# Down-projection weight splitting moved from GpSimd to VectorE, with the fourth weight sums taken one step ahead and the second-pass loads on the sync queue rescheduled

A Trainium2 kernel in raw Bass, reviewed for correctness before it was run.

## The reference

~~~python
import math
import jax, jax.numpy as jnp
from jax import lax
import numpy as np
D_MODEL = 1024
BATCH = 1
SEQ = 512
DEPTH = 1
CHUNK = 64
HEAD_DIM = 64
Q_BLOCK = 128
A_HEADS = 4
A_QK = A_HEADS * 2 * HEAD_DIM
A_WIDTH = A_HEADS * 2 * HEAD_DIM
B_HEADS = 8
B_KV_HEADS = 2
B_WINDOW_CHUNKS = 2
B_WIDTH = B_HEADS * HEAD_DIM
B_KV = B_KV_HEADS * HEAD_DIM
C_HEADS = 8
C_LEFT_CHUNKS = 8
C_WIDTH = C_HEADS * HEAD_DIM
C_MAX_REL = 256
C_REL_SIZE = C_MAX_REL + CHUNK
T5_BUCKETS = 32
T5_MAX_DIST = 128
D_FF = 2816
CONV_W = 3
N_BRANCHES = 3
EPS = 1e-6
NEG_INF = -1e30
IN_SIZES = [A_QK, A_QK, A_WIDTH, B_WIDTH, B_KV, B_KV, C_WIDTH, C_WIDTH, C_WIDTH]
IN_COLS = sum(IN_SIZES)
SPLIT_POINTS = [int(v) for v in np.cumsum(IN_SIZES)[:-1]]
kernel_name = "hybrid_gated_streaming_encoder"
def rmsnorm(x, g, eps=EPS):
    xf = x.astype(jnp.float32)
    y = xf * lax.rsqrt(jnp.mean(xf * xf, axis=-1, keepdims=True) + eps)
    return (y * g.astype(jnp.float32)).astype(x.dtype)
def t5_bucket(rel):
    nb = T5_BUCKETS // 2
    max_exact = nb // 2
    ret = jnp.where(rel > 0, nb, 0)
    n = jnp.abs(rel)
    nf = jnp.maximum(n, 1).astype(jnp.float32)
    large = max_exact + (jnp.log(nf / max_exact) / math.log(T5_MAX_DIST / max_exact)
                         * (nb - max_exact)).astype(jnp.int32)
    large = jnp.minimum(large, nb - 1)
    return ret + jnp.where(n < max_exact, n, large)
def t5_bias(table, rel):
    return jnp.moveaxis(table[t5_bucket(rel)], -1, 0).astype(jnp.float32)
def diff_attention(q, k, v, t5_tab, lam, lam_init, subln_g):
    seq = q.shape[1]
    scale = HEAD_DIM ** -0.5
    outs = []
    for blk in range(seq // Q_BLOCK):
        q0 = blk * Q_BLOCK
        k_len = q0 + Q_BLOCK
        s = jnp.einsum('bqhmd,bkhmd->bhmqk', q[:, q0:k_len], k[:, :k_len]).astype(jnp.float32) * scale
        q_pos = q0 + jnp.arange(Q_BLOCK)
        k_pos = jnp.arange(k_len)
        bias = t5_bias(t5_tab, k_pos[None, :] - q_pos[:, None])
        allowed = (k_pos[None, :] // CHUNK) <= (q_pos[:, None] // CHUNK)
        s = jnp.where(allowed, s + bias[None, :, None], NEG_INF)
        p = jax.nn.softmax(s, axis=-1)
        w = p[:, :, 0] - lam * p[:, :, 1]
        outs.append(jnp.einsum('bhqk,bkhe->bqhe', w.astype(v.dtype), v[:, :k_len]))
    o = jnp.concatenate(outs, axis=1)
    o = rmsnorm(o, subln_g, eps=1e-5) * (1.0 - lam_init)
    return o.reshape(o.shape[0], seq, A_WIDTH)
def sliding_window_sink_attention(q, k, v, t5_tab, sinks):
    bsz, seq = q.shape[:2]
    nc = seq // CHUNK
    rep = B_HEADS // B_KV_HEADS
    band = B_WINDOW_CHUNKS * CHUNK
    scale = HEAD_DIM ** -0.5
    qc = q.reshape(bsz, nc, CHUNK, B_KV_HEADS, rep, HEAD_DIM)
    idx = jnp.arange(nc)[:, None] + jnp.arange(B_WINDOW_CHUNKS)[None, :]
    def gather_band(t):
        tc = t.reshape(bsz, nc, CHUNK, B_KV_HEADS, HEAD_DIM)
        tp = jnp.pad(tc, ((0, 0), (B_WINDOW_CHUNKS - 1, 0), (0, 0), (0, 0), (0, 0)))
        return tp[:, idx].reshape(bsz, nc, band, B_KV_HEADS, HEAD_DIM)
    kb, vb = gather_band(k), gather_band(v)
    s = jnp.einsum('bcqgrd,bckgd->bcgrqk', qc, kb).astype(jnp.float32) * scale
    rel = jnp.arange(band)[None, :] - (B_WINDOW_CHUNKS - 1) * CHUNK - jnp.arange(CHUNK)[:, None]
    bias = t5_bias(t5_tab, rel).reshape(B_KV_HEADS, rep, CHUNK, band)
    valid = (jnp.arange(nc)[:, None] + jnp.arange(band)[None, :] // CHUNK) >= (B_WINDOW_CHUNKS - 1)
    s = jnp.where(valid[None, :, None, None, None, :], s + bias, NEG_INF)
    sink = jnp.broadcast_to(sinks.astype(jnp.float32).reshape(B_KV_HEADS, rep, 1, 1), s.shape[:-1] + (1,))
    p = jax.nn.softmax(jnp.concatenate([s, sink], axis=-1), axis=-1)[..., :band]
    o = jnp.einsum('bcgrqk,bckgd->bcqgrd', p.astype(v.dtype), vb)
    return o.reshape(bsz, seq, B_WIDTH)
def chunk_band_attention(q, k, v, rel_tab):
    bsz, seq = q.shape[:2]
    nc = seq // CHUNK
    nb = C_LEFT_CHUNKS + 1
    band = nb * CHUNK
    scale = HEAD_DIM ** -0.5
    qc = q.reshape(bsz, nc, CHUNK, C_HEADS, HEAD_DIM)
    idx = jnp.arange(nc)[:, None] + jnp.arange(nb)[None, :]
    def gather_band(t):
        tc = t.reshape(bsz, nc, CHUNK, C_HEADS, HEAD_DIM)
        tp = jnp.pad(tc, ((0, 0), (C_LEFT_CHUNKS, 0), (0, 0), (0, 0), (0, 0)))
        return tp[:, idx].reshape(bsz, nc, band, C_HEADS, HEAD_DIM)
    kb, vb = gather_band(k), gather_band(v)
    s = jnp.einsum('bcqhd,bckhd->bchqk', qc, kb).astype(jnp.float32) * scale
    rel = jnp.arange(band)[None, :] - C_LEFT_CHUNKS * CHUNK - jnp.arange(CHUNK)[:, None]
    rel_idx = jnp.clip(rel, -C_MAX_REL, CHUNK - 1) + C_MAX_REL
    bias = jnp.moveaxis(rel_tab[rel_idx], -1, 0).astype(jnp.float32)
    valid = (jnp.arange(nc)[:, None] + jnp.arange(band)[None, :] // CHUNK) >= C_LEFT_CHUNKS
    s = jnp.where(valid[None, :, None, None, :], s + bias, NEG_INF)
    p = jax.nn.softmax(s, axis=-1)
    o = jnp.einsum('bchqk,bckhd->bcqhd', p.astype(v.dtype), vb)
    return o.reshape(bsz, seq, C_WIDTH)
def conv_ffn(u, w_up, conv_w, conv_b, w_down):
    h = u @ w_up
    h = lax.conv_general_dilated(h, conv_w[:, None, :], window_strides=(1,),
                                 padding=((CONV_W - 1, 0),),
                                 dimension_numbers=('NWC', 'WIO', 'NWC'),
                                 feature_group_count=2 * D_FF) + conv_b
    gate, up = jnp.split(h, 2, axis=-1)
    return (jax.nn.gelu(gate, approximate=True) * up) @ w_down
def setup_inputs(seed: int = 0) -> dict:
    key = jax.random.key(seed)
    ks = jax.random.split(key, 24)
    def nrm(k, shape, scale):
        return jax.random.normal(k, shape, jnp.float32) * scale
    return {
        'x': nrm(ks[0], (BATCH, SEQ, D_MODEL), 1.0),
        'w_in': nrm(ks[1], (DEPTH, D_MODEL, IN_COLS), D_MODEL ** -0.5),
        'lambda_q1': nrm(ks[2], (DEPTH, HEAD_DIM), 0.1),
        'lambda_k1': nrm(ks[3], (DEPTH, HEAD_DIM), 0.1),
        'lambda_q2': nrm(ks[4], (DEPTH, HEAD_DIM), 0.1),
        'lambda_k2': nrm(ks[5], (DEPTH, HEAD_DIM), 0.1),
        'subln_g': 1.0 + nrm(ks[6], (DEPTH, 2 * HEAD_DIM), 0.02),
        't5_table': nrm(ks[7], (T5_BUCKETS, A_HEADS + B_HEADS), 0.5),
        'sinks': nrm(ks[8], (DEPTH, B_HEADS), 0.5),
        'c_rel_table': nrm(ks[9], (DEPTH, C_REL_SIZE, C_HEADS), 0.5),
        'w_proj_a': nrm(ks[10], (DEPTH, A_WIDTH, D_MODEL), A_WIDTH ** -0.5),
        'w_proj_b': nrm(ks[11], (DEPTH, B_WIDTH, D_MODEL), B_WIDTH ** -0.5),
        'w_proj_c': nrm(ks[12], (DEPTH, C_WIDTH, D_MODEL), C_WIDTH ** -0.5),
        'w_gate': nrm(ks[13], (DEPTH, D_MODEL, N_BRANCHES * D_MODEL), D_MODEL ** -0.5),
        'b_gate': nrm(ks[14], (DEPTH, N_BRANCHES * D_MODEL), 0.1),
        'w_out': nrm(ks[15], (DEPTH, D_MODEL, D_MODEL), D_MODEL ** -0.5),
        'g_pre_mix': 1.0 + nrm(ks[16], (DEPTH, D_MODEL), 0.02),
        'g_post_mix': 1.0 + nrm(ks[17], (DEPTH, D_MODEL), 0.02),
        'g_pre_ffn': 1.0 + nrm(ks[18], (DEPTH, D_MODEL), 0.02),
        'g_post_ffn': 1.0 + nrm(ks[19], (DEPTH, D_MODEL), 0.02),
        'w_ffn_up': nrm(ks[20], (DEPTH, D_MODEL, 2 * D_FF), D_MODEL ** -0.5),
        'conv_w': nrm(ks[21], (DEPTH, CONV_W, 2 * D_FF), CONV_W ** -0.5),
        'conv_b': nrm(ks[22], (DEPTH, 2 * D_FF), 0.02),
        'w_ffn_down': nrm(ks[23], (DEPTH, D_FF, D_MODEL), D_FF ** -0.5),
    }
def reference(x, w_in, lambda_q1, lambda_k1, lambda_q2, lambda_k2, subln_g, t5_table, sinks,
              c_rel_table, w_proj_a, w_proj_b, w_proj_c, w_gate, b_gate, w_out,
              g_pre_mix, g_post_mix, g_pre_ffn, g_post_ffn, w_ffn_up, conv_w, conv_b, w_ffn_down):
    bsz, seq, _ = x.shape
    h = x
    for i in range(DEPTH):
        u = rmsnorm(h, g_pre_mix[i])
        proj = u @ w_in[i]
        qa, ka, va, qb, kb, vb, qc, kc, vc = jnp.split(proj, SPLIT_POINTS, axis=-1)
        lam_init = 0.8 - 0.6 * math.exp(-0.3 * i)
        lam = (jnp.exp(jnp.sum(lambda_q1[i].astype(jnp.float32) * lambda_k1[i].astype(jnp.float32)))
               - jnp.exp(jnp.sum(lambda_q2[i].astype(jnp.float32) * lambda_k2[i].astype(jnp.float32)))
               + lam_init)
        ya = diff_attention(qa.reshape(bsz, seq, A_HEADS, 2, HEAD_DIM),
                            ka.reshape(bsz, seq, A_HEADS, 2, HEAD_DIM),
                            va.reshape(bsz, seq, A_HEADS, 2 * HEAD_DIM),
                            t5_table[:, :A_HEADS], lam, lam_init, subln_g[i])
        yb = sliding_window_sink_attention(qb.reshape(bsz, seq, B_HEADS, HEAD_DIM),
                                           kb.reshape(bsz, seq, B_KV_HEADS, HEAD_DIM),
                                           vb.reshape(bsz, seq, B_KV_HEADS, HEAD_DIM),
                                           t5_table[:, A_HEADS:], sinks[i])
        yc = chunk_band_attention(qc.reshape(bsz, seq, C_HEADS, HEAD_DIM),
                                  kc.reshape(bsz, seq, C_HEADS, HEAD_DIM),
                                  vc.reshape(bsz, seq, C_HEADS, HEAD_DIM),
                                  c_rel_table[i])
        gates = jax.nn.sigmoid(u @ w_gate[i] + b_gate[i]).reshape(bsz, seq, N_BRANCHES, D_MODEL)
        mixed = (gates[:, :, 0] * (ya @ w_proj_a[i])
                 + gates[:, :, 1] * (yb @ w_proj_b[i])
                 + gates[:, :, 2] * (yc @ w_proj_c[i]))
        h = h + rmsnorm(mixed @ w_out[i], g_post_mix[i])
        u = rmsnorm(h, g_pre_ffn[i])
        h = h + rmsnorm(conv_ffn(u, w_ffn_up[i], conv_w[i], conv_b[i], w_ffn_down[i]), g_post_ffn[i])
    return h
_drawn_inputs = setup_inputs
def setup_inputs(seed=0):
    import zlib
    import numpy as np
    out = dict(_drawn_inputs(seed))
    spreads = {}
    factors = {'subln_g': 3.289,
     'sinks': 64.0,
     'g_post_mix': 3.477,
     'g_pre_ffn': 3.493,
     'g_post_ffn': 17.39,
     'conv_b': 3.564}
    for name, (base, spread) in spreads.items():
        noise = np.random.default_rng([zlib.crc32(name.encode()), seed]).standard_normal(out[name].shape)
        drawn = base * np.exp(spread * noise) if base else spread * noise
        out[name] = __import__('jax').numpy.asarray(drawn.astype(out[name].dtype))
    for name, factor in factors.items():
        out[name] = (out[name] * factor).astype(out[name].dtype)
    return out
~~~

## The kernel before

This version passed the check below.

Parts that the change does not touch are left out, as marked.

~~~python
import concourse.bass as bass
from concourse import mybir
from contextlib import ExitStack
ALU = mybir.AluOpType
ACT = mybir.ActivationFunctionType
F32 = mybir.dt.float32
F32R = mybir.dt.float32r
P = 128
SEQ, D = 512, 1024
CHUNK = 64
KT = D // P
TT = SEQ // P
FF = 2816
FT = FF // P
A_HEADS, PAIR_HEADS = 4, 8
UNITS = 12
SLOTS = UNITS * TT
RING = 4
SLOT_CUTS = {"A": (0, 5, 11, 17, 24), "C": (0, 5, 10, 16, 24), "B": (0, 6, 11, 17, 24)}
WARM_UP = (5, 4, 20)
LO_PIECES = 4
EPS, SUB_EPS = 1e-6, 1e-5
LAM_INIT = 0.2
NEG = -1e30
LOWEST = -3.0e38
BIAS_LEN = SEQ - 1 + CHUNK
REL0 = SEQ - 1
DIAG = SEQ - P
QA, KA, VA, QB, KB, VB, QC, KC, VC = 0, 512, 1024, 1536, 2048, 2176, 2304, 2816, 3328
Y_HI, Y_LO = 0, UNITS
QK_PG, V_PG, PT_PG, K_LAST_PG = 24, 34, 38, 42
Q_LO_PG = Y_HI + 10
MIX_HI, MIX_LO = 24, 32
EARLY_PG = 6
FH = FT // 2
PASS2_PG = (0, 3, 6, 9)
JUNK_PG = 12
LAST_PAIR_AT = 6
DOWN_SLOTS = (2, 3, 0)
DOWN_ORDER = (0, 2, 3, 1)
BY_TILE, BY_PRODUCT = 4, 3
N_PAGES = 2 * FT
SC_BANK, PT_BANK, O_BANK, G_BANK = 0, 2, 4, 6
P_PAGE, YTOK_PAGE, BIAS_PAGE = 0, 2, 4
SINK_OUT = 256
T_ATT = 3 * 9 + 3 * 3 + 2
T_MIX = 4 * KT
T_OUT = KT
T_UP = 2 * FT
B_MIX = T_ATT
B_OUT = B_MIX + T_MIX
B_UP = B_OUT + T_OUT
B_DOWN = B_UP + T_UP
# ... lines 54 to 96 left out
TILES, STEPS, FINISH = attention_gemms()
QK_TILES = [t for t, (kind, _) in enumerate(TILES) if kind in "qk"]
# ... lines 99 to 108 left out
def build_encoder(nc, x, w_in, lambda_q1, lambda_k1, lambda_q2, lambda_k2, subln_g, t5_table, sinks,
# ... lines 110 to 120 left out
    h_dram = nc.dram_tensor("residual_tokens", [TT, P, D], F32, kind="Internal")
    act2_dram = nc.dram_tensor("second_tokens", [FH - 1, P, 768], F32, kind="Internal")
    bias_dram = nc.dram_tensor("bias_by_distance", [heads_all, BIAS_LEN], F32, kind="Internal")
    with ExitStack() as ctx:
        def sb(name, shape, dtype=F32):
            return ctx.enter_context(nc.sbuf_tensor(name, shape, dtype))
        def sem(name):
            return ctx.enter_context(nc.semaphore(name))
# ... lines 129 to 161 left out
        psum = ctx.enter_context(nc.psum_tensor("banks", [P, 8, 512], F32))
# ... lines 163 to 197 left out
        def pass2_parts(m):
            pair = pages[:, PASS2_PG[m % 4]:PASS2_PG[m % 4] + 3, :].rearrange("p a n -> p (a n)")
            return pair[:, 0:768], pair[:, 768:1536]
        def down_buffer(n):
            b = n % 4
            if b < 2:
                r = (2, 0)[b]
                return [w[:, r:r + 2, :].rearrange("p r n -> p (r n)") for w in (whi, wlo)]
            return [u[:, 4 * (b - 2):4 * (b - 1), :].rearrange("p k n -> p (k n)") for u in (u_hi, u_lo)]
        def down_part(n, part):
            hi, lo = down_buffer(n)
            return hi[:, 512 * part:512 * part + 512], lo[:, 512 * part:512 * part + 512]
        def down_raw(n):
            row = raw[:, DOWN_SLOTS[n % 3], :]
            return row[:, 0:512], row[:, 512:1024]
        def half_raw(n):
            return raw[:, 1, 512 * (n % 2):512 * (n % 2) + 512]
        def t2_page(k):
            if k < 5:
                return scratch[:, k, :]
# ... lines 218 to 225 left out
        def tiled(page):
            return page.rearrange("p (t n) -> p t n", n=P)
        def v_page(u, part):
            return V_PG + 2 * ((u if u < 8 else 8) % 2) + part
        def v_parts(u):
# ... lines 231 to 242 left out
        def k_page(u, m):
            return QK_PG + 5 * (u % 2) + 3 + m
        def k_shared_page(group, part):
            return (QK_PG + 2, K_LAST_PG)[group] + part
        def turn_bank(u):
# ... lines 248 to 323 left out
        conv = sem("conv")
        gelu_done = sem("gelu_done")
        act_hi = sem("act_hi")
        act_lo = sem("act_lo")
        down_done = sem("down_done")
        act_sums = sem("act_sums")
        h_stored = sem("h_stored")
        h_again = [sem(f"h_again{t}") for t in range(TT)]
        act2_stored = sem("act2_stored")
        act2_loaded = [sem(f"act2_loaded{i}") for i in range(2)]
        down_loaded = [sem(f"down_loaded{r}") for r in range(3)]
        half_loaded = [sem(f"half_loaded{r}") for r in range(2)]
        t_sums = sem("t_sums")
        t4_sums = sem("t4_sums")
        down_hi = sem("down_hi")
        down2_hi = sem("down2_hi")
        b11_lo = sem("b11_lo")
        t1_lo = sem("t1_lo")
        t2_lo = sem("t2_lo")
        t3_lo = sem("t3_lo")
        b21_lo = sem("b21_lo")
        b22_lo = sem("b22_lo")
        t4_lo = sem("t4_lo")
        act2_lo = sem("act2_lo")
        down_used = sem("down_used")
        m1_done = sem("m1_done")
        m5_first = sem("m5_first")
        m6_done = sem("m6_done")
        m7_done = sem("m7_done")
        m1_copied = sem("m1_copied")
        u2_done = sem("u2_done")
        e21_done = sem("e21_done")
        e21_back = sem("e21_back")
        c22_done = sem("c22_done")
        e12_done = sem("e12_done")
        block = ctx.enter_context(nc.Block())
        def norm_count(n, t):
            return (t + 1, 4 + 2 * t + 1, 4 + 2 * t + 2, 12 + DOWN_ORDER.index(t) + 1)[n]
        M1_BANKS, M5_BANKS, M7_BANKS, M6_BANKS = (0, 2), (1, 3), (4, 6), (5, 7)
        def y_count(u, half):
            return 4 + 4 * TT + 2 * (u - 8) + half + 1
        def y_count_c(s):
            return 4 + s - 4 * TT + 1
# ... lines 367 to 372 left out
        def y_parts(u, half):
            out = []
            bank = psum[:, O_BANK + half, :].rearrange("p (t m n) -> p t m n", t=2, m=2)[:, :, :, ::-1]
            for m in range(2):
                out.append((bank[0:CHUNK, :, m], bank[CHUNK:P, :, m], slice(CHUNK * m, CHUNK * (m + 1)),
                            slice(2 * P * half, 2 * P * (half + 1))))
            return out
        @block.sync
        def _(sp):
# ... lines 382 to 404 left out
            def by_row(t, r, src):
                load(t, r, (raw[:, r, 0:512], raw[:, r, 512:1024]), (src[:, 0:512], src[:, 512:1024]))
            def load_bias(b, head):
                pg = BIAS_PAGE + b % 4
# ... lines 409 to 467 left out
            def load_up(i):
                for j in range(2):
                    for c in range(2):
                        t = i * 4 + (B_UP + 2 * j + c)
                        ring_free(t)
                        by_k(t, (B_UP + 2 * j + c) % RING, up_v[:, :, i + (FH * j + FT * c), :])
            def store_second(i):
                sp.wait_ge(act_sums, 4 * i + 4)
                sp.dma_start(act2_dram[i], second_raw).then_inc(act2_stored, 16)
            for i in range(2):
                load_up(i)
            for t in range(TT):
                sp.wait_ge(h_done, t + 1)
                sp.dma_start(h_dram[t], x_tok[:, t, :]).then_inc(h_stored, 16)
            for i in range(2, FH):
                load_up(i)
                store_second(i - 2)
            def load_down(n):
                if n < 3:
                    ring_free(B_DOWN + n)
                elif n < FH + 3:
                    sp.wait_ge(b11_lo, n - 2)
                    sp.wait_ge(t1_lo, n - 2)
                else:
                    sp.wait_ge(b21_lo, n - FH - 2)
                    sp.wait_ge(b22_lo, n - FH - 2)
                for dst, c in zip(down_raw(n), (slice(0, 512), slice(512, 1024))):
                    sp.dma_start(dst, down_v[:, n, c]).then_inc(down_loaded[n % 3], 16)
            def load_half(n):
                if n < 2:
                    ring_free(B_DOWN + 3)
                else:
                    sp.wait_ge(t3_lo, n - 1)
                sp.dma_start(half_raw(n), down_v[:, FH + n, 512:1024]).then_inc(half_loaded[n % 2], 16)
            for n in range(3):
                load_down(n)
            load_half(0)
            load_half(1)
            store_second(FH - 2)
            def load_second(m):
                if m == 0:
                    sp.wait_ge(act2_stored, 16 * (FH - 1))
                    sp.wait_ge(h_stored, 16 * TT)
                if m >= 2:
                    sp.wait_ge(act2_lo, m - 1)
                sp.dma_start(second_again(m), act2_dram[m]).then_inc(act2_loaded[m % 2], 16)
            for n in range(2, FH):
                load_half(n)
                load_down(n + 1)
                if n >= FH - 2:
                    load_second(n - FH + 2)
            for n in range(FH + 1, FT):
                load_down(n)
                if n - FH + 1 < FH - 1:
                    load_second(n - FH + 1)
                if n == FT - 2:
                    sp.wait_ge(t4_lo, 7)
                    for t in (0, 1):
                        sp.dma_start(x_tok[:, t, :], h_dram[t]).then_inc(h_again[t], 16)
                    sp.dma_start(g_post_2, g_post_ffn[0].partition_broadcast(P)).then_inc(gain_ffn_loaded, 16)
            sp.wait_ge(act2_lo, FH - 1)
            for t in (2, 3):
                sp.dma_start(x_tok[:, t, :], h_dram[t]).then_inc(h_again[t], 16)
            for i, t in enumerate(DOWN_ORDER[:-1]):
                sp.wait_ge(h_done, TT + i + 1)
                sp.dma_start(out_rows[t], x_tok[:, t, :]).then_inc(stored, 16)
            for h in range(2):
                sp.wait_ge(h_done, 2 * TT + h)
                c = slice(h * D // 2, (h + 1) * D // 2)
                sp.dma_start(out_rows[DOWN_ORDER[-1]][:, c], x_tok[:, DOWN_ORDER[-1], c]).then_inc(stored, 16)
            sp.wait_ge(stored, 16 * (TT + 1))
        @block.gpsimd
        def _(pool):
            pool.memset(ident[:], 0.0).then_inc(ident_zero, 1)
            pool.memset(minus_half[:], -0.5).then_inc(ident_zero, 1)
            pool.wait_ge(ident_zero, 1)
            pool.affine_select(out=ident[:], in_=ident[:], compare_op=ALU.not_equal, fill=1.0, base=0,
                               pattern=[[-1, P]], channel_multiplier=1).then_inc(ident_done, 1)
            pool.wait_ge(ident_zero, 2)
            def w_lo(t, r):
                pool.wait_ge(w_hi_done, t + 1)
                for i in range(LO_PIECES):
                    c = slice(1024 // LO_PIECES * i, 1024 // LO_PIECES * (i + 1))
                    last = pool.tensor_tensor(wlo[:, r, c], raw[:, r, c], whi[:, r, c].bitcast(F32), ALU.subtract)
                last.then_inc(w_lo_done, 1)
            def w_lo_early(t, pieces=slice(0, LO_PIECES)):
                pool.wait_ge(w_hi_done, t + 1)
                hi, lo = split_tile(t)
                for i in range(LO_PIECES)[pieces]:
                    c = slice(1024 // LO_PIECES * i, 1024 // LO_PIECES * (i + 1))
                    last = pool.tensor_tensor(lo[:, c], raw[:, t % RING, c], hi[:, c].bitcast(F32), ALU.subtract)
                if pieces.stop == LO_PIECES:
                    last.then_inc(w_lo_done, 1)
# ... lines 561 to 609 left out
                    pool.memset(scratch[0:CHUNK, BIAS_PAGE + 2 * h:BIAS_PAGE + 2 * h + 2, DIAG - CHUNK:DIAG], NEG)\
                        .then_inc(mask_b_done, 1)
                    pool.wait_ge(mask_b_done, h + 1)
            for t in range(RING):
                if split_slot(T_ATT + t) == SLOTS:
                    w_lo(T_ATT + t, (T_ATT + t) % RING)
            with pool.Fori(0, (B_UP - B_MIX - RING) // 4, 1) as i:
                for j in range(4):
                    w_lo(i * 4 + (B_MIX + RING + j), (B_MIX + RING + j) % RING)
            for t in range(TT):
                if t == 0:
                    w_lo_early(B_UP)
                rstd(1, t)
                if t < TT - 1:
                    w_lo_early(B_UP + 1 + t, slice(0, LO_PIECES // 2))
                rstd(2, t)
                if t < TT - 1:
                    w_lo_early(B_UP + 1 + t, slice(LO_PIECES // 2, LO_PIECES))
            with pool.Fori(0, (T_UP - RING) // 4, 1) as i:
                for j in range(4):
                    w_lo(i * 4 + (B_UP + RING + j), (B_UP + RING + j) % RING)
            def in_halves(lo, src, hi):
                for c in (slice(0, 256), slice(256, 512)):
                    last = pool.tensor_tensor(lo[:, c], src[:, c], hi[:, c].bitcast(F32), ALU.subtract)
                return last
            for n in range(FH):
                pool.wait_ge(down_hi, 4 * n + 1)
                hi, lo = down_part(n, 0)
                in_halves(lo, down_raw(n)[0], hi).then_inc(b11_lo, 1)
            for m in range(FH):
                hi, lo = down_part(FH + m, 1)
                pool.wait_ge(down2_hi, 3 * m + 1)
                in_halves(lo, down_raw(FH + m)[1], hi).then_inc(b22_lo, 1)
            for t in DOWN_ORDER[:-1]:
                rstd(3, t)
            t, c = DOWN_ORDER[-1], norm_count(3, DOWN_ORDER[-1])
            ms = norm_ms[:, 3, t:t + 1]
            pool.wait_ge(squares, c)
            pool.tensor_scalar(ms, norm_ss[:, 3, t:t + 1], 1.0 / D, EPS, ALU.mult, ALU.add).then_inc(mean_done, 1)
            pool.wait_ge(squares, c + 1)
            pool.wait_ge(mean_done, c)
            pool.tensor_scalar(last_ss[:], last_ss[:], 1.0 / D, ms, ALU.mult, ALU.add).then_inc(mean_done, 1)
            pool.wait_ge(mean_done, c + 1)
            pool.tensor_tensor(norm_rstd[:, 3, t:t + 1], last_ss[:], minus_half[:, 0:1], ALU.pow)\
                .then_inc(rstd_done, 1)
        @block.scalar
        def _(act):
            def w_hi(t, r, n):
                act.wait_ge(raw_loaded[r], 32 * (n + 1))
                act.copy(whi[:, r, :], raw[:, r, :]).then_inc(w_hi_done, 1)
            def w_hi_at(t):
                if t >= RING:
                    act.wait_ge(tile_used, t - RING + 1)
                w_hi(t, t % RING, t // RING)
# ... lines 664 to 845 left out
            def w_hi_early(t):
                act.wait_ge(raw_loaded[t % RING], 32 * (t // RING + 1))
                act.copy(split_tile(t)[0], raw[:, t % RING, :]).then_inc(w_hi_done, 1)
            for t in range(B_UP, B_UP + RING - 1):
                w_hi_early(t)
# ... lines 851 to 872 left out
            def ffn_unit(f, i, j, more=True):
                first = B_UP + 2 * j
                fc = (0 if i is None else i) + FH * j
                for c in range(2):
# ... lines 877 to 881 left out
                    act.activation(wide[:, 4 + 2 * j + c, :], psum[:, 2 * j + c, :], ACT.Identity,
                                   scale=cols[:, 88:132][:, ds(fc + FT * c)],
                                   bias=cols[:, 132:176][:, ds(fc + FT * c)]).then_inc(taps, 1)
                    if more:
                        w_hi(t, (first + c) % RING, n + 1)
# ... lines 887 to 907 left out
            def split_first(n):
                buffer_free(n)
                act.wait_ge(down_loaded[n % 3], 32 * (n // 3 + 1))
                act.copy(down_part(n, 0)[0], down_raw(n)[0]).then_inc(down_hi, 1)
                act.wait_ge(t_sums, 3 * n + 2)
                act.copy(down_part(n, 1)[0], down_raw(n)[1]).then_inc(down_hi, 1)
                act.copy(down_part(n, 3)[0], half_raw(n)).then_inc(down_hi, 1)
                act.wait_ge(t_sums, 3 * n + 3)
                act.copy(down_part(n, 2)[0], t2_page(n)).then_inc(down_hi, 1)
            def split_second(m):
                n = FH + m
                buffer_free(n)
                act.wait_ge(down_loaded[n % 3], 32 * (n // 3 + 1))
                act.copy(down_buffer(n)[0][:, 0:1024], raw[:, DOWN_SLOTS[n % 3], :]).then_inc(down2_hi, 1)
                act.wait_ge(t4_sums, m + 1)
                act.copy(down_part(n, 2)[0], t2_page(m)).then_inc(down2_hi, 1)
                if m < FH - 1:
                    act.wait_ge(act2_loaded[m % 2], 16 * (m // 2 + 1))
                act.copy(pass2_parts(m)[0], second_again(m)).then_inc(down2_hi, 1)
            ffn_unit(2 * FH - 2, FH - 1, 0, False)
            split_first(0)
# ... lines 929 to 953 left out
        def _(dve):
# ... lines 955 to 959 left out
            def u_low(t, done):
                dve.wait_ge(u_hi_done, done + t + 1)
                cols_t = slice(t * P, (t + 1) * P)
                dve.tensor_tensor(u_lo[:, :, cols_t], turned_tokens(t, done),
                                  u_hi[:, :, cols_t].bitcast(F32), sub).then_inc(u_lo_done, 1)
            dve.memset(ones_row, 1.0).then_inc(ones_set, 1)
            dve.memset(pages[CHUNK:P, QK_PG + 2:QK_PG + 8:5, :].bitcast(F32), 0.0).then_inc(q_lo_cleared, 1)
# ... lines 967 to 973 left out
            def tables():
# ... lines 975 to 990 left out
                dve.wait_ge(lam_exps, 1)
                dve.tensor_tensor(lam_dif[:], lam_exp[:, 1:2], lam_exp[:, 0:1], sub).then_inc(lam_done, 1)
                dve.wait_ge(lam_done, 1)
                dve.tensor_scalar(neg_lam[:], lam_dif[:], -LAM_INIT, None, ALU.add).then_inc(lam_done, 1)
# ... lines 995 to 1033 left out
            def probs_low(s):
# ... lines 1035 to 1038 left out
                if branch(u) != "B":
                    n = P * len(blocks)
                    dve.tensor_tensor(pages[:, PT_PG + 2:PT_PG + 2 + maps, 0:n], psum[:, PT_BANK:PT_BANK + maps, 0:n],
                                      pages[:, PT_PG:PT_PG + maps, 0:n].bitcast(F32), sub).then_inc(probs_lo, 1)
                else:
                    for b, (_, p0, nk) in enumerate(blocks):
# ... lines 1045 to 1049 left out
            def y_low_a(u):
                dve.wait_ge(y_hi, u + 1)
                hi, lo = tiled(pages[:, Y_HI + u, :].bitcast(F32)), tiled(pages[:, Y_LO + u, :])
                dve.scalar_tensor_tensor(out=lo, in0=turned_rows(turn_bank(u + 1)), scalar=sub_col[:],
                                         in1=hi, op0=ALU.mult, op1=sub).then_inc(y_lo, 1)
            def y_low(s):
                u, qt = divmod(s, TT)
                dve.wait_ge(y_hi, y_count(u, qt // 2))
                rest = v_feat[:, 0:2 * P].rearrange("p (t n) -> p t n", t=2)
                for _, by_v_lo, rows, to in y_parts(u, qt // 2):
                    hi = pages[rows, Y_HI + u, to].rearrange("p (t n) -> p t n", t=2)
                    dve.tensor_tensor(rest[rows], by_v_lo, hi.bitcast(F32), sub).then_inc(y_rest, 1)
                dve.wait_ge(y_rest, 2 * (y_count(u, qt // 2) - 4 - 4 * TT))
                for by_v_hi, _, rows, to in y_parts(u, qt // 2):
# ... lines 1064 to 1162 left out
            for s in range(SLOTS):
# ... lines 1164 to 1172 left out
                if qt == 0 and u <= 8:
                    dve.wait_ge(v_hi, u + 1)
                    dve.tensor_tensor(v_parts(u)[1], turned_v(u), v_parts(u)[0].bitcast(F32), sub).then_inc(v_lo, 1)
                if qt == 2 and 1 <= u <= 4:
                    y_low_a(u - 1)
# ... lines 1178 to 1182 left out
            def mix_unit(m, i, j):
# ... lines 1184 to 1200 left out
                dve.tensor_tensor(pages[:, m + MIX_LO, :], scratch[:, 6 + j, :], pages[:, m + MIX_HI, :].bitcast(F32),
                                  sub).then_inc(mix_lo, 1)
            for j in range(2):
                mix_unit(j, None, j)
# ... lines 1205 to 1212 left out
            def residual(n, t, src, count, parts=1):
                dve.wait_ge(scaled, count)
                dve.wait_ge(rstd_done, norm_count(n, t))
                for i in range(parts):
                    c = slice(i * D // parts, (i + 1) * D // parts)
                    dve.scalar_tensor_tensor(out=x_tok[:, t, c], in0=src[:, c], scalar=norm_rstd[:, n, t:t + 1],
                                             in1=x_tok[:, t, c], op0=ALU.mult, op1=ALU.add).then_inc(h_done, 1)
# ... lines 1220 to 1243 left out
            def ffn_taps(f, i, j):
                for c in range(2):
                    y = wide[:, 4 + 2 * j + c, :]
                    dve.wait_ge(taps, f * 2 + (c + 1))
                    for back in (1, 2):
                        if back == 2:
                            dve.wait_ge(conv, f * 5 + (2 * c + 1))
                        tap = cols[:, 44 * (2 - back):44 * (3 - back)]
                        fc = (0 if i is None else i) + (FH * j + FT * c)
                        tap = tap[:, fc:fc + 1] if isinstance(fc, int) else tap[:, bass.ds(fc, 1)]
                        dve.scalar_tensor_tensor(out=y[:, back:SEQ], in0=psum[:, 2 * j + c, 0:SEQ - back], scalar=tap,
# ... lines 1255 to 1259 left out
            def token_sums(i):
                a11, a21, a12, a22 = (src[:, c] for src in (first_tokens, second_raw)
                                      for c in (slice(0, 256), slice(256, 512)))
                s1, s2, s4 = mixed_sums[:, 0:256], mixed_sums[:, 256:512], second_raw[:, 512:768]
                dve.wait_ge(conv, i * 10 + 10)
                dve.tensor_tensor(s1, a21, a22, ALU.add).then_inc(act_sums, 1)
                dve.tensor_tensor(a21, a11, a21, sub).then_inc(act_sums, 1)
                dve.wait_ge(act_sums, i * 4 + 1)
                dve.tensor_tensor(s2, s1, a11, sub).then_inc(act_sums, 1)
                dve.wait_ge(act_sums, i * 4 + 3)
                dve.tensor_tensor(s4, a12, s2, sub).then_inc(act_sums, 1)
                for part, src in enumerate((first_tokens, mixed_sums)):
                    dve.wait_ge(act_hi, i * 2 + (part + 1))
                    dve.tensor_tensor(pages[:, i * 4 + (2 * part + 1), :], src,
                                      pages[:, i * 4 + 2 * part, :].bitcast(F32), sub).then_inc(act_lo, 1)
            def ffn_pair(i):
                k = 0 if i is None else i
                ffn_taps(k * 2, i, 0)
                ffn_product(k * 2, 0, first_tokens)
                ffn_taps(k * 2 + 1, i, 1)
                if i is not None:
                    dve.wait_ge(act2_stored, i * 16)
                ffn_product(k * 2 + 1, 1, second_raw[:, 0:512])
                token_sums(k)
            ffn_pair(None)
            with dve.Fori(1, FH - 1, 1) as i:
                ffn_pair(i)
            def buffer_free(n):
                if n == 0:
                    dve.wait_ge(tile_used, B_DOWN - 2)
                elif n < 4:
                    dve.wait_ge(tile_used, B_DOWN)
                else:
                    dve.wait_ge(down_used, n - 3)
            def split_first(n):
                b11, b12 = down_raw(n)
                b22 = half_raw(n)
                buffer_free(n)
                dve.wait_ge(down_loaded[n % 3], 32 * (n // 3 + 1))
                dve.wait_ge(half_loaded[n % 2], 16 * (n // 2 + 1))
                dve.tensor_tensor(b22, b22, b12, sub).then_inc(t_sums, 1)
                dve.tensor_tensor(b12, b12, b11, sub).then_inc(t_sums, 1)
                dve.wait_ge(t_sums, 3 * n + 1)
                dve.tensor_tensor(t2_page(n), b22, b11, ALU.add).then_inc(t_sums, 1)
                dve.wait_ge(down_hi, 4 * n + 2)
                hi, lo = down_part(n, 1)
                dve.tensor_tensor(lo, b12, hi.bitcast(F32), sub).then_inc(t1_lo, 1)
                dve.wait_ge(down_hi, 4 * n + 3)
                hi, lo = down_part(n, 3)
                dve.tensor_tensor(lo, b22, hi.bitcast(F32), sub).then_inc(t3_lo, 1)
                dve.wait_ge(down_hi, 4 * n + 4)
                hi, lo = down_part(n, 2)
                dve.tensor_tensor(lo, t2_page(n), hi.bitcast(F32), sub).then_inc(t2_lo, 1)
            def split_second(m):
                n = FH + m
                b21 = down_raw(n)[0]
                t4 = t2_page(m)
                buffer_free(n)
                dve.wait_ge(down_loaded[n % 3], 32 * (n // 3 + 1))
                dve.tensor_tensor(t4, b21, t4, sub).then_inc(t4_sums, 1)
                dve.wait_ge(down2_hi, 3 * m + 1)
                hi, lo = down_part(n, 0)
                dve.tensor_tensor(lo, b21, hi.bitcast(F32), sub).then_inc(b21_lo, 1)
                dve.wait_ge(down2_hi, 3 * m + 2)
                hi, lo = down_part(n, 2)
                dve.tensor_tensor(lo, t4, hi.bitcast(F32), sub).then_inc(t4_lo, 1)
                dve.wait_ge(down2_hi, 3 * m + 3)
                hi, lo = pass2_parts(m)
                dve.tensor_tensor(lo, second_again(m), hi.bitcast(F32), sub).then_inc(act2_lo, 1)
            ffn_taps(2 * FH - 2, FH - 1, 0)
            ffn_product(2 * FH - 2, 0, first_tokens)
            dve.wait_ge(h_stored, 16 * TT)
            split_first(0)
            ffn_taps(2 * FH - 1, FH - 1, 1)
            split_first(1)
            dve.wait_ge(act2_stored, 16 * (FH - 1))
            ffn_product(2 * FH - 1, 1, second_raw[:, 0:512])
            for n in range(2, FH):
                split_first(n)
                if n == LAST_PAIR_AT:
                    token_sums(FH - 1)
            split_second(0)
            def keep_u2(t):
                dve.wait_ge(m1_copied, t + 1)
                dve.tensor_tensor(kept_part(t), psum[:, M6_BANKS[t], :], kept_part(t), ALU.add).then_inc(u2_done, 1)
            def make_e21(t, dst):
                dve.wait_ge(u2_done, t + 1)
# ... lines 1347 to 1367 left out
            for i, t in enumerate(DOWN_ORDER):
# ... lines 1369 to 1373 left out
                else:
                    for h in range(2):
                        dve.wait_ge(squares, norm_count(3, t) + h)
                        half = slice(512 * h, 512 * (h + 1))
                        dve.tensor_tensor(page[:, half], psum[:, 2 * t + h, :], g_post_2[:, half], ALU.mult)\
                           .then_inc(scaled, 1)
# ... lines 1380 to 1382 left out
        def _(pe):
# ... lines 1384 to 1580 left out
            def mix_unit(m, i, j):
# ... lines 1582 to 1589 left out
                def w_ready(c):
                    pe.wait_ge(w_lo_done, first + c + 1 if i is None else i * 8 + (first + c + 1))
                for c in range(2):
                    if i is not None or j == 1:
# ... lines 1594 to 1643 left out
            def ffn_unit(f, i, j):
# ... lines 1645 to 1647 left out
                for c in range(2):
                    r = (first + c) % RING
                    pe.wait_ge(w_lo_done, first + c + 1 if i is None else i * 4 + (first + c + 1))
                    for k in range(KT):
                        mm = triple(psum[:, 2 * j + c, :], whi_k[:, r, k, :], wlo_k[:, r, k, :],
                                    u_hi[:, k, :], u_lo[:, k, :], k == 0, k == KT - 1)
                    mm.then_inc(tile_used, 1)
            def up_half(c, h):
                pe.wait_ge(w_lo_done, B_UP + c + 1)
                half = slice(2 * P * h, 2 * P * (h + 1))
                w_hi_t, w_lo_t = (w.rearrange("p (k n) -> p k n", n=P) for w in split_tile(B_UP + c))
                for k in range(KT):
# ... lines 1660 to 1669 left out
            for c in range(RING):
                up_half(c, 1)
            with pe.Fori(1, FT // 2, 1) as i:
                for j in range(2):
                    ffn_unit(i * 2 + j, i, j)
            def mixed_tokens(k, i):
                pg = 4 * k + 2 * (i // 2)
                c = slice(256 * (i % 2), 256 * (i % 2) + 256)
                return pages[:, pg, c], pages[:, pg + 1, c]
            def second_tokens(m, i):
                return [part[:, 256 * i:256 * i + 256] for part in pass2_parts(m)]
            def product(bank, t, act_parts, w_parts, start, stop):
                c = slice(P * t, P * t + P)
                return triple(psum[:, bank, :], act_parts[0][:, c], act_parts[1][:, c], *w_parts, start, stop)
            def product_onto(bank, t, act_parts, w_parts):
                c, dst = slice(P * t, P * t + P), psum[:, bank, :]
                a_hi, a_lo = act_parts[0][:, c], act_parts[1][:, c]
                pe.matmul(dst, a_hi, w_parts[0], start=False, stop=False, skip_group_check=True)
                pe.matmul(dst, a_hi, w_parts[1], start=False, stop=False, skip_group_check=True)
                return pe.matmul(dst, a_lo, w_parts[0], start=False, stop=False, skip_group_check=True)
            def m1(k, t):
                return product(M1_BANKS[t], t, mixed_tokens(k, 0), down_part(k, 0), k == 0, k == FH - 1)
            def m5(k, t):
                return product(M5_BANKS[t], t, mixed_tokens(k, 2), down_part(k, 1), k == 0, k == FH - 1)
            def m6(k, t):
                return product(M6_BANKS[t], t, mixed_tokens(k, 3), down_part(k, 2), k == 0, k == FH - 1)
            def m7(k, t):
                return product(M7_BANKS[t], t, mixed_tokens(k, 1), down_part(k, 3), k == 0, k == FH - 1)
            def m2(m, t):
                return product_onto(M1_BANKS[t], t, second_tokens(m, 0), down_part(FH + m, 0))
            def m3(m, t):
                return product_onto(M5_BANKS[t], t, second_tokens(m, 2), down_part(FH + m, 1))
            def m4(m, t):
                return product_onto(M7_BANKS[t], t, second_tokens(m, 1), down_part(FH + m, 2))
            def first_ready(k):
                pe.wait_ge(act_lo, 2 * k + 2)
            pe.wait_ge(t2_lo, 1)
            pe.wait_ge(t3_lo, 1)
            pe.wait_ge(b11_lo, 1)
            pe.wait_ge(t1_lo, 1)
            first_ready(0)
# ... lines 1711 to 1714 left out
            for t in range(2):
                pe.wait_ge(conv, 5 * (FT - 2 + t) + 4)
                m1(0, t)
                mm = m5(0, t)
            mm.then_inc(down_used, 1)
            for k in range(1, FH - BY_PRODUCT):
                first_ready(k)
                for ready, make in ((b11_lo, m1), (t1_lo, m5), (t3_lo, m7), (t2_lo, m6)):
                    pe.wait_ge(ready, k + 1)
                    for t in range(2):
                        mm = make(k, t)
                mm.then_inc(down_used, 1)
            late = range(FH - BY_PRODUCT, FH)
            for ready, make, done in ((b11_lo, m1, m1_done), (t2_lo, m6, m6_done), (t3_lo, m7, m7_done)):
                for k in late:
                    if make is m1:
                        first_ready(k)
                    pe.wait_ge(ready, k + 1)
                    for t in range(2):
                        mm = make(k, t)
                mm.then_inc(done, 1)
            pe.wait_ge(t1_lo, FH)
            for k in late:
                mm = m5(k, 0)
            mm.then_inc(m5_first, 1)
            for k in late:
                m5(k, 1).then_inc(down_used, 1)
            def second_ready(m):
                pe.wait_ge(b21_lo, m + 1)
                pe.wait_ge(act2_lo, m + 1)
            def by_pair(m, make):
                if make is m4:
                    pe.wait_ge(t4_lo, m + 1)
                if make is m3:
                    pe.wait_ge(b22_lo, m + 1)
                for t in range(2):
                    mm = make(m, t)
                return mm
            pe.wait_ge(m1_copied, 2)
            for m in range(2):
                second_ready(m)
                by_pair(m, m2)
                if m == 0:
                    pe.wait_ge(e21_back, 2)
                by_pair(m, m4)
            pe.wait_ge(e12_done, 2)
            for m in range(2):
                by_pair(m, m3).then_inc(down_used, 1)
            for m in range(2, FH - BY_TILE):
                second_ready(m)
                by_pair(m, m2)
                by_pair(m, m4)
                by_pair(m, m3).then_inc(down_used, 1)
            last = range(FH - BY_TILE, FH)
            for m in last:
                second_ready(m)
                m2(m, 0)
            for m in last:
                pe.wait_ge(b22_lo, m + 1)
                mm = m3(m, 0)
            mm.then_inc(down_done, 1)
            for t in range(2):
                for m in last:
                    pe.wait_ge(t4_lo, m + 1)
                    mm = m4(m, t)
                mm.then_inc(down_done, 1)
            for make in (m2, m3):
                for m in last:
                    mm = make(m, 1)
                mm.then_inc(down_done, 1)
_INS = ['x', 'w_in', 'lambda_q1', 'lambda_k1', 'lambda_q2', 'lambda_k2', 'subln_g', 't5_table', 'sinks',
        'c_rel_table', 'w_proj_a', 'w_proj_b', 'w_proj_c', 'w_gate', 'b_gate', 'w_out', 'g_pre_mix',
        'g_post_mix', 'g_pre_ffn', 'g_post_ffn', 'w_ffn_up', 'conv_w', 'conv_b', 'w_ffn_down']
_OUTS = [((1, 512, 1024), 'float32')]
def kernel(**inputs):
    import numpy as _np
    import concourse.bacc as _bacc
    from concourse import mybir as _mybir
    from concourse.bass_utils import run_bass_kernel_spmd as _run
    nc = _bacc.Bacc("TRN2", target_bir_lowering=False, num_devices=1)
    arrays, args = {}, []
    for name in _INS:
        a = _np.ascontiguousarray(inputs[name])
        arrays[f"in_{name}_dram"] = a
        args.append(nc.dram_tensor(f"in_{name}_dram", a.shape, _mybir.dt.from_np(a.dtype), kind="ExternalInput").ap())
    for i, (shape, dtype) in enumerate(_OUTS):
        dt = _mybir.dt.from_np(_np.dtype(dtype))
        args.append(nc.dram_tensor(f"out_{i}_dram", shape, dt, kind="ExternalOutput").ap())
# ... lines 1803 to 1807 left out
~~~

## The change

The low parts of the down-projection weights that GpSimd computed (`b11_lo`, `b22_lo`) are now computed on VectorE. In the second pass both 512-column halves are split by one 1024-column subtraction, so `b21_lo` covers both and `b22_lo` is dropped. `fourth_sum(m + 1)` is issued inside `split_second(m)` so that ScalarE can round the next T4 earlier. The sync queue is reordered so that weight loads run ahead of the reloads of the second-half activations.

~~~diff
--- before.py
+++ after.py
@@ -341,9 +341,8 @@
         t1_lo = sem("t1_lo")
         t2_lo = sem("t2_lo")
         t3_lo = sem("t3_lo")
         b21_lo = sem("b21_lo")
-        b22_lo = sem("b22_lo")
         t4_lo = sem("t4_lo")
         act2_lo = sem("act2_lo")
         down_used = sem("down_used")
         m1_done = sem("m1_done")
@@ -485,13 +484,11 @@
             def load_down(n):
                 if n < 3:
                     ring_free(B_DOWN + n)
                 elif n < FH + 3:
-                    sp.wait_ge(b11_lo, n - 2)
                     sp.wait_ge(t1_lo, n - 2)
                 else:
                     sp.wait_ge(b21_lo, n - FH - 2)
-                    sp.wait_ge(b22_lo, n - FH - 2)
                 for dst, c in zip(down_raw(n), (slice(0, 512), slice(512, 1024))):
                     sp.dma_start(dst, down_v[:, n, c]).then_inc(down_loaded[n % 3], 16)
             def load_half(n):
                 if n < 2:
@@ -513,19 +510,22 @@
                 sp.dma_start(second_again(m), act2_dram[m]).then_inc(act2_loaded[m % 2], 16)
             for n in range(2, FH):
                 load_half(n)
                 load_down(n + 1)
-                if n >= FH - 2:
-                    load_second(n - FH + 2)
-            for n in range(FH + 1, FT):
-                load_down(n)
-                if n - FH + 1 < FH - 1:
-                    load_second(n - FH + 1)
-                if n == FT - 2:
+            load_second(0)
+            load_second(1)
+            load_down(FH + 1)
+            load_down(FH + 2)
+            for m in range(FH - 3):
+                load_down(FH + 3 + m)
+                if m + 2 < FH - 1:
+                    load_second(m + 2)
+                if m == 6:
                     sp.wait_ge(t4_lo, 7)
                     for t in (0, 1):
                         sp.dma_start(x_tok[:, t, :], h_dram[t]).then_inc(h_again[t], 16)
                     sp.dma_start(g_post_2, g_post_ffn[0].partition_broadcast(P)).then_inc(gain_ffn_loaded, 16)
+            load_second(FH - 2)
             sp.wait_ge(act2_lo, FH - 1)
             for t in (2, 3):
                 sp.dma_start(x_tok[:, t, :], h_dram[t]).then_inc(h_again[t], 16)
             for i, t in enumerate(DOWN_ORDER[:-1]):
@@ -627,20 +627,8 @@
                     w_lo_early(B_UP + 1 + t, slice(LO_PIECES // 2, LO_PIECES))
             with pool.Fori(0, (T_UP - RING) // 4, 1) as i:
                 for j in range(4):
                     w_lo(i * 4 + (B_UP + RING + j), (B_UP + RING + j) % RING)
-            def in_halves(lo, src, hi):
-                for c in (slice(0, 256), slice(256, 512)):
-                    last = pool.tensor_tensor(lo[:, c], src[:, c], hi[:, c].bitcast(F32), ALU.subtract)
-                return last
-            for n in range(FH):
-                pool.wait_ge(down_hi, 4 * n + 1)
-                hi, lo = down_part(n, 0)
-                in_halves(lo, down_raw(n)[0], hi).then_inc(b11_lo, 1)
-            for m in range(FH):
-                hi, lo = down_part(FH + m, 1)
-                pool.wait_ge(down2_hi, 3 * m + 1)
-                in_halves(lo, down_raw(FH + m)[1], hi).then_inc(b22_lo, 1)
             for t in DOWN_ORDER[:-1]:
                 rstd(3, t)
             t, c = DOWN_ORDER[-1], norm_count(3, DOWN_ORDER[-1])
             ms = norm_ms[:, 3, t:t + 1]
@@ -1298,8 +1286,11 @@
                 dve.wait_ge(down_loaded[n % 3], 32 * (n // 3 + 1))
                 dve.wait_ge(half_loaded[n % 2], 16 * (n // 2 + 1))
                 dve.tensor_tensor(b22, b22, b12, sub).then_inc(t_sums, 1)
                 dve.tensor_tensor(b12, b12, b11, sub).then_inc(t_sums, 1)
+                dve.wait_ge(down_hi, 4 * n + 1)
+                hi, lo = down_part(n, 0)
+                dve.tensor_tensor(lo, b11, hi.bitcast(F32), sub).then_inc(b11_lo, 1)
                 dve.wait_ge(t_sums, 3 * n + 1)
                 dve.tensor_tensor(t2_page(n), b22, b11, ALU.add).then_inc(t_sums, 1)
                 dve.wait_ge(down_hi, 4 * n + 2)
                 hi, lo = down_part(n, 1)
@@ -1309,21 +1300,26 @@
                 dve.tensor_tensor(lo, b22, hi.bitcast(F32), sub).then_inc(t3_lo, 1)
                 dve.wait_ge(down_hi, 4 * n + 4)
                 hi, lo = down_part(n, 2)
                 dve.tensor_tensor(lo, t2_page(n), hi.bitcast(F32), sub).then_inc(t2_lo, 1)
+            def fourth_sum(m):
+                n = FH + m
+                dve.wait_ge(down_loaded[n % 3], 32 * (n // 3 + 1))
+                t4 = t2_page(m)
+                dve.tensor_tensor(t4, down_raw(n)[0], t4, sub).then_inc(t4_sums, 1)
             def split_second(m):
                 n = FH + m
-                b21 = down_raw(n)[0]
-                t4 = t2_page(m)
+                if m == 0:
+                    fourth_sum(0)
                 buffer_free(n)
-                dve.wait_ge(down_loaded[n % 3], 32 * (n // 3 + 1))
-                dve.tensor_tensor(t4, b21, t4, sub).then_inc(t4_sums, 1)
                 dve.wait_ge(down2_hi, 3 * m + 1)
-                hi, lo = down_part(n, 0)
-                dve.tensor_tensor(lo, b21, hi.bitcast(F32), sub).then_inc(b21_lo, 1)
+                hi, lo = (part[:, 0:1024] for part in down_buffer(n))
+                dve.tensor_tensor(lo, raw[:, DOWN_SLOTS[n % 3], :], hi.bitcast(F32), sub).then_inc(b21_lo, 1)
+                if m + 1 < FH:
+                    fourth_sum(m + 1)
                 dve.wait_ge(down2_hi, 3 * m + 2)
                 hi, lo = down_part(n, 2)
-                dve.tensor_tensor(lo, t4, hi.bitcast(F32), sub).then_inc(t4_lo, 1)
+                dve.tensor_tensor(lo, t2_page(m), hi.bitcast(F32), sub).then_inc(t4_lo, 1)
                 dve.wait_ge(down2_hi, 3 * m + 3)
                 hi, lo = pass2_parts(m)
                 dve.tensor_tensor(lo, second_again(m), hi.bitcast(F32), sub).then_inc(act2_lo, 1)
             ffn_taps(2 * FH - 2, FH - 1, 0)
@@ -1744,10 +1740,8 @@
                 pe.wait_ge(act2_lo, m + 1)
             def by_pair(m, make):
                 if make is m4:
                     pe.wait_ge(t4_lo, m + 1)
-                if make is m3:
-                    pe.wait_ge(b22_lo, m + 1)
                 for t in range(2):
                     mm = make(m, t)
                 return mm
             pe.wait_ge(m1_copied, 2)
@@ -1769,9 +1763,8 @@
             for m in last:
                 second_ready(m)
                 m2(m, 0)
             for m in last:
-                pe.wait_ge(b22_lo, m + 1)
                 mm = m3(m, 0)
             mm.then_inc(down_done, 1)
             for t in range(2):
                 for m in last:
~~~

## The check

The check is the build for the chip, then a run in the instruction-level simulator with its race detector on. The run must end, and the outputs must be finite and agree with the reference within bounds. The ways it can end:

A. it passes
B. a data race: two accesses to the same memory (SBUF, PSUM or DRAM) that nothing orders, a PSUM bank conflict among them
C. a semaphore race: a wait that different increments can meet, or an increment or clear that is not ordered with a wait and can change what the wait sees
D. deadlock or hang: instructions wait on each other for ever, whether the build finds the cycle, the simulator stops, or the run times out
E. NaN or inf turns up in an output or on the way
F. wrong values: finite, but they differ from the reference by more than the check allows
G. a read of memory that was never written or still holds another tile's data, or an access out of bounds
H. the build refuses the kernel: no space, an operand or instruction that the hardware rules do not allow, or a check of the builder such as low-precision accumulation
I. the chip stops the program with an error

## The review, before the run

Constants: FT = 22, FH = 11. `act2_dram` has ten entries, 0 to 9. `load_down` must cover 0 to 21, and `load_second` must cover 0 to 9 once each.

**Sync queue, second pass (least trusted place).** The old code ran `load_second(0..1)` at n = 9, 10 and `load_second(2..9)` at n = 12..19, which is ten loads.

The new code calls `load_second(0)` and `load_second(1)`, then loops `for m in range(FH - 3)`, so m = 0..7. `load_down(FH + 3 + m)` gives 14..21, which is correct. The guard `if m + 2 < FH - 1` is m + 2 < 10, true on every trip, so the loop issues `load_second(2..9)`. After the loop comes `load_second(FH - 2)`, which is `load_second(9)` again.

Entry 9 is therefore loaded twice. Both calls wait only for `act2_lo` >= 8, so the second wait is already met. Two DMAs into the same `second_again(9)` bytes are then in flight back to back. The Trainium skill's page "DMA: Bandwidth & Descriptors" says that sharing a queue does not order the writes of two DMAs; only a wait on the completion semaphore does.

- Semaphore count: entries 1, 3, 5, 7, 9 bring `act2_loaded[1]` to 80, and the repeat brings it to 96. ScalarE waits for 16 * (9 // 2 + 1) = 80. One load of entry 9 is enough to meet that, and nothing waits for 96.
- Readers: `act.copy(pass2_parts(m)[0], second_again(m))` and VectorE's `act2_lo` subtraction can both read while the repeated DMA still writes.
- Later writes: `sp.wait_ge(act2_lo, FH - 1)` shows that the readers finished, not that the repeat landed. `load_second(0)` waits on `h_stored`, which suggests that the buffer lies in `x_tok`. If so, the `x_tok` reloads for t = 2, 3 are also unordered against it.

The repeat carries identical bytes, so values may survive in the simulator. The unordered accesses remain. The ambiguous 80 is a semaphore race too, but the repeat's memory write precedes its increment, so a memory race is the likelier first report.

**First pass.** `b11_lo` now follows `buffer_free(n)`, the load wait and `down_hi` 4n+1. ScalarE's 4n+1 copy needs no VectorE work later than that point, so the new wait closes no cycle. `load_down(3..13)` waits for `t1_lo` n-2. VectorE issues `t1_lo` after the `b11` subtraction and the T2 sum, and ScalarE's reads of both halves come before it through `down_hi`. Dropping the `b11_lo` wait is safe.

**Second-pass split.** ScalarE already rounds columns 0:1024 before `down2_hi` 3m+1. The new subtraction has [P, 1024] operands throughout. `fourth_sum(m)` makes the `down_loaded` wait earlier on the same engine. `load_down(14..21)` waits for `b21_lo` n-13, which covers both halves of the slot's earlier tile. PE's `second_ready` waits on `b21_lo` before any `m3` of that m, so removing `b22_lo` is safe.

**T4.** `fourth_sum(m + 1)` writes only `t2_page(m + 1)`, whose T2 readers finished in the first pass. The `t4_lo` subtraction waits for `down2_hi` 3m+2, which follows `t4_sums` m+1.

**Deadlock.** `fourth_sum(1)` needs load 12, which has no second-pass dependency. For m >= 2, `fourth_sum(m + 1)` needs `load_down(12 + m)`, requiring `b21_lo` m-1 and, through the preceding reload, `act2_lo` m-2; both are earlier on VectorE. `load_second(8)` waits for `act2_lo` 7, which already implies the following `t4_lo` 7. No cycle was found.

**GpSimd, numerics, build.** GpSimd goes straight to the final `rstd` waits. The arithmetic is unchanged, and no visible use of `b22_lo` remains.

Chances: A 5%, B 59%, C 27%, D 2%, E 1%, F 3%, G 1%, H 2%, I 0%.

Forecast: B.

## The result

The version failed with a data race.

~~~text
RaceCondition: Single-core race (core 0)
WRITE(scratch) without proper synchronization with prior op WRITE(scratch) that updates act2_loaded1 to 80, but this WRITE only waited on act2_loaded1 >= 64. Both are SDMA packets (numbered per (queue, engine) ring, over the whole run, in the order their producers registered them): prior is packets on HWDGE queue of SP (qSPDynamicHW) engines 0,1,2,3,4,5,6,7,8,9,10,11,12,13,14,15 (#380 on engine 0); current is packets on HWDGE queue of SP (qSPDynamicHW) engines 0,1,2,3,4,5,6,7,8,9,10,11,12,13,14,15 (#381 on engine 0): same ring (engine 0), but no packet from #380 up to (not including) #381 carr [cut]
Prior Instruction I-730 :  SP DMACopy wait:S[act2_lo]>=8 out=[dt.float32@scratch_set+3328:[[4096, 128], [1, 768]]] in=[dt.float32@second_tokens_set+884736:[[768, 128], [1, 768]]] queue=qSPDynamicHW mode=Copy oob_is_err=True cce_op=AluOpType.bypass single_packet=False ant_dge_precooked=True  update:S[act2_loaded1]+=16
Current Instruction I-732 :  SP DMACopy wait:S[act2_lo]>=8 out=[dt.float32@scratch_set+3328:[[4096, 128], [1, 768]]] in=[dt.float32@second_tokens_set+884736:[[768, 128], [1, 768]]] queue=qSPDynamicHW mode=Copy oob_is_err=True cce_op=AluOpType.bypass single_packet=False ant_dge_precooked=True  update:S[act2_loaded1]+=16
~~~

## The repair

A later version passed the same check. Against the failing version:

~~~diff
--- before.py
+++ after.py
@@ -518,19 +518,18 @@
             for m in range(FH - 3):
                 load_down(FH + 3 + m)
                 if m + 2 < FH - 1:
                     load_second(m + 2)
                 if m == 6:
                     sp.wait_ge(t4_lo, 7)
                     for t in (0, 1):
                         sp.dma_start(x_tok[:, t, :], h_dram[t]).then_inc(h_again[t], 16)
                     sp.dma_start(g_post_2, g_post_ffn[0].partition_broadcast(P)).then_inc(gain_ffn_loaded, 16)
-            load_second(FH - 2)
             sp.wait_ge(act2_lo, FH - 1)
             for t in (2, 3):
                 sp.dma_start(x_tok[:, t, :], h_dram[t]).then_inc(h_again[t], 16)
             for i, t in enumerate(DOWN_ORDER[:-1]):
                 sp.wait_ge(h_done, TT + i + 1)
                 sp.dma_start(out_rows[t], x_tok[:, t, :]).then_inc(stored, 16)
             for h in range(2):
                 sp.wait_ge(h_done, 2 * TT + h)
                 c = slice(h * D // 2, (h + 1) * D // 2)
~~~

## Why

The fault is in the rewritten second-pass schedule of the sync queue, where entry 9 of `act2_dram` is loaded twice.

With FH = 11 the loop is `for m in range(FH - 3):`, so m runs from 0 to 7. Its guard `if m + 2 < FH - 1:` means m + 2 < 10, which holds on every trip. The loop therefore calls `load_second(2)` through `load_second(9)`. The line after it, `load_second(FH - 2)`, calls `load_second(9)` again. The earlier version made its last call at n = 19 and loaded each of the ten entries once.

The tool text shows the same pair. Both DMAs read `second_tokens_set+884736`, and 884736 = 9 * 128 * 768, which is the start of entry 9. Both write 768 columns per partition at `scratch_set+3328`, and both carry `wait:S[act2_lo]>=8`.

The numbers in the message follow from the semaphores:

- Entries 1, 3, 5 and 7 bring `act2_loaded[1]` to 64, and the first load of entry 9 brings it to 80.
- Both calls wait for `act2_lo` >= m - 1 = 8.
- VectorE raises `act2_lo` to 8 in `split_second(7)`, after it waits for `down2_hi` 3 * 7 + 3.
- ScalarE makes that copy after waiting for `act2_loaded[1]` >= 16 * (7 // 2 + 1) = 64.

So the second DMA knows only that the count reached 64. Nothing tells it that the first one, which raises the count to 80, has landed. That is the reported "only waited on act2_loaded1 >= 64". The two DMAs share a queue, but the checker does not accept that as an order between their writes.

The repair deletes `load_second(FH - 2)` and nothing else in the diff shown. This cures the fault and does not merely hide it. The call had no purpose, since the loop already loads entry 9. With it gone there is one write of that entry, and the semaphore stops at 80, the value ScalarE waits for. The readers of `second_again(9)` no longer have a writer beside them.

The move of the low parts to VectorE, the removal of `b22_lo` and its waits, `fourth_sum`, and the rest of the queue order all stay in the version that passes. They have nothing to do with the failure.

The run stopped at the write-against-write pair. The evidence does not settle whether a race between the repeated write and its readers, or a semaphore race on the count of 80, would have been reported next. It also does not show what values the failing version would have produced.

## On a chip

It could do harm: the page "DMA: Bandwidth & Descriptors" in the Trainium skill says that when two DMAs in flight share one semaphore, engines finishing the later one can fill the count that a waiter expects from the earlier one, so ScalarE's wait for 80 could pass while part of entry 9 has not landed and older bytes remain. The repeated write itself carries the same bytes, so it would do damage if those columns were reused before it landed, which the code shown does not settle. No run on a chip is shown.

## The review in hindsight

The review was right, and for the right reason. The deciding step was to write out the trips: "The guard `if m + 2 < FH - 1` is m + 2 < 10, true on every trip, so the loop issues `load_second(2..9)`." Setting that against the call after the loop gave the double load. The review then noted that the `act2_lo` >= 8 wait was already met by the second call, so nothing separated the two DMAs. It judged a memory race likelier than a semaphore race to be reported first, and the tool reported a race between the two writes.

One side remark concerns a pair that the tool did not report. From the `h_stored` wait the review suggested that the buffer lies in `x_tok`, and it built a further hazard against the `x_tok` reloads on that. The tool places the entry 9 buffer in `scratch`, columns 3328 to 4095, and `x_tok` is a view of `scratch`. The remark was marked as conditional and the forecast did not depend on it.

The passing later version, which differs only by the deleted call, bears out, as far as this check tests, the findings that the moved splits, the dropped waits and the new order were safe.

## What to carry to other kernels

When a schedule of loads is rewritten with a loop and calls before or after it, list every index that each part issues and check that each needed index appears exactly once. Evaluate the guard at the last trip: one that never turns false may have absorbed the trailing case. Compare the final semaphore total with the largest value any wait expects, since a total one increment above it can point to an extra DMA. On the sync queue, a repeated DMA into the same bytes needs a wait that shows the first one complete; sharing the queue is not enough.
